# A change to a kernel

A Trainium2 kernel in raw Bass for eight cores. Each change is traced through the code before it is run; then its result is given, and at the end why.

## The inputs

From the reference program:

~~~python
D_MODEL = 1024
BATCH = 16
SEQ = 2048
DEPTH = 1
MEM_LEN = 256
D_S5 = D_MODEL // 2
D_LRU = D_MODEL - D_S5
S5_GROUP = 16
S5_GROUPS = D_S5 // S5_GROUP
S5_STATE = 64
LRU_HEADS = 8
LRU_HEAD_DIM = D_LRU // LRU_HEADS
CONV_WIDTH = 4
LRU_C = 8.0
D_FF = 4 * D_MODEL
CA_HEADS = 4
CA_HEAD_DIM = D_MODEL // CA_HEADS
D_IN = D_S5 + 2 * D_LRU
ALPHA = (2 * DEPTH) ** 0.25
BETA = (8 * DEPTH) ** -0.25
LN_EPS = 1e-5
RMS_EPS = 1e-6
def setup_inputs(seed: int = 0) -> dict:
    key = jax.random.key(seed)
    ks = iter(jax.random.split(key, 48))
    nrm = lambda shape, s: s * jax.random.normal(next(ks), shape, jnp.float32)
    L = DEPTH
    x = jax.random.normal(next(ks), (BATCH, SEQ, D_MODEL), jnp.float32)
    mem = jax.random.normal(next(ks), (BATCH, MEM_LEN, D_MODEL), jnp.float32)
    n = jnp.arange(S5_STATE, dtype=jnp.float32)
    s5_a_re = -0.5 + nrm((L, S5_GROUPS, S5_STATE), 0.01)
    s5_a_im = jnp.pi * n + nrm((L, S5_GROUPS, S5_STATE), 0.01)
    s5_log_dt = jax.random.uniform(next(ks), (L, S5_GROUPS), jnp.float32,
                                   math.log(1e-3), math.log(1e-1))
    u_a = jax.random.uniform(next(ks), (L, D_LRU), jnp.float32, 0.9, 0.999)
    a0 = u_a ** (1.0 / LRU_C)
    lru_lambda = jnp.log(a0) - jnp.log1p(-a0)
    return {
        "x": x,
        "mem": mem,
        "ln_in_g": 1.0 + nrm((D_MODEL,), 0.02),
        "ln_in_b": nrm((D_MODEL,), 0.02),
        "w_in": nrm((L, D_MODEL, D_IN), D_MODEL ** -0.5),
        "s5_a_re": s5_a_re,
        "s5_a_im": s5_a_im,
        "s5_log_dt": s5_log_dt,
        "s5_b_re": nrm((L, S5_GROUPS, S5_STATE, S5_GROUP), (2.0 * S5_GROUP) ** -0.5),
        "s5_b_im": nrm((L, S5_GROUPS, S5_STATE, S5_GROUP), (2.0 * S5_GROUP) ** -0.5),
        "s5_c_re": nrm((L, S5_GROUPS, S5_GROUP, S5_STATE), (2.0 * S5_STATE) ** -0.5),
        "s5_c_im": nrm((L, S5_GROUPS, S5_GROUP, S5_STATE), (2.0 * S5_STATE) ** -0.5),
        "s5_d": nrm((L, S5_GROUPS, S5_GROUP), 1.0),
        "s5_w_glu": nrm((L, D_S5, D_S5), D_S5 ** -0.5),
        "s5_b_glu": nrm((L, D_S5), 0.02),
        "conv_w": nrm((L, CONV_WIDTH, D_LRU), CONV_WIDTH ** -0.5),
        "conv_b": nrm((L, D_LRU), 0.02),
        "lru_w_a": nrm((L, LRU_HEADS, LRU_HEAD_DIM, LRU_HEAD_DIM), LRU_HEAD_DIM ** -0.5),
        "lru_b_a": nrm((L, LRU_HEADS, LRU_HEAD_DIM), 0.02),
        "lru_w_x": nrm((L, LRU_HEADS, LRU_HEAD_DIM, LRU_HEAD_DIM), LRU_HEAD_DIM ** -0.5),
        "lru_b_x": nrm((L, LRU_HEADS, LRU_HEAD_DIM), 0.02),
        "lru_lambda": lru_lambda,
        "g_s5": 1.0 + nrm((L, D_S5), 0.02),
        "g_lru": 1.0 + nrm((L, D_LRU), 0.02),
        "w_mix_out": nrm((L, D_MODEL, D_MODEL), BETA * D_MODEL ** -0.5),
        "ln1_g": 1.0 + nrm((L, D_MODEL), 0.02),
        "ln1_b": nrm((L, D_MODEL), 0.02),
        "mem_ln_g": 1.0 + nrm((L, D_MODEL), 0.02),
        "mem_ln_b": nrm((L, D_MODEL), 0.02),
        "w_q": nrm((L, D_MODEL, D_MODEL), D_MODEL ** -0.5),
        "w_k": nrm((L, D_MODEL, D_MODEL), D_MODEL ** -0.5),
        "w_v": nrm((L, D_MODEL, D_MODEL), BETA * D_MODEL ** -0.5),
        "w_o": nrm((L, D_MODEL, D_MODEL), BETA * D_MODEL ** -0.5),
        "ln2_g": 1.0 + nrm((L, D_MODEL), 0.02),
        "ln2_b": nrm((L, D_MODEL), 0.02),
        "w_ff1": nrm((L, D_MODEL, D_FF), BETA * D_MODEL ** -0.5),
        "w_ff2": nrm((L, D_FF, D_MODEL), BETA * D_FF ** -0.5),
        "ln3_g": 1.0 + nrm((L, D_MODEL), 0.02),
        "ln3_b": nrm((L, D_MODEL), 0.02),
    }
~~~

## The kernel

This version passes the check below. Parts that the changes do not touch are left out, as marked.

~~~python
import math
import numpy as np
import concourse.bass as bass
import concourse.mybir as mybir
from concourse.bass_utils import run_bass_kernel_spmd
F32 = mybir.dt.float32
BF16 = mybir.dt.bfloat16
AF = mybir.ActivationFunctionType
ALU = mybir.AluOpType
NCORES = 8
D = 1024
SEQ = 2048
NTOK = 4096
# ... lines 14 to 16 left out
LN_EPS = 1e-5
RMS_EPS = 1e-6
NT = 512
NCH = NTOK // NT
PI = math.pi
VC = {}
# ... lines 23 to 65 left out
class Count:
# ... lines 67 to 69 left out
    def mark(self, ins):
        self.value += 1
        ins.then_inc(self.sem, 1)
        return self.sem, self.value
# ... lines 74 to 81 left out
def build_program():
    nc = bass.Bass("TRN2", target_bir_lowering=False)
    PE, ACT, DVE, POOL, SP = nc.tensor, nc.scalar, nc.vector, nc.gpsimd, nc.sync
    S = Sems(nc)
# ... lines 86 to 98 left out
    for name, n in [("in", 3), ("k", 2), ("v", 2), ("glu", 1), ("mix", 2), ("q", 2), ("o", 2), ("ff1a", 4), ("ff2a", 4),
                    ("ff1b", 4), ("ff2b", 4)]:
        cols = 2048 if name == "glu" else 4096
        W32[name] = din("w_" + name, [n, 128, cols])
        WBF[name] = nc.dram_tensor("bf_" + name, [n, 128, cols], BF16).ap()
    outT = nc.dram_tensor("outT", [D, NTOK], F32, kind="ExternalOutput").ap()
    xT_v = xT.rearrange("(kt p) n -> p kt n", p=128)
    memT_v = memT.rearrange("(kt p) n -> p kt n", p=128)
    outT_v = outT.rearrange("(kt p) n -> p kt n", p=128)
# ... lines 108 to 111 left out
    bank = [nc.alloc_psum_tensor(f"bank{i}", [128, 512], F32) for i in range(8)]
    ar = Arena(nc, nc.sbuf_base + 31 - (nc.sbuf_base + 31) % 32)
    vecs = ar.new("vecs", [128, NV], F32)
    ones_ln = ar.new("ones_ln", [128, 128], BF16)
# ... lines 116 to 147 left out
    VV = ar.new("VV", [128, 2, D], BF16)
    at_r = ar.at
    R = [ar.new(f"R{i}", [128, 8, NT], F32) for i in range(2)]
    ba = ar.new("ba", [128, 8, NT], BF16)
    bb = ar.new("bb", [128, 8, NT], BF16)
    E = ar.new("E", [128, 4, NT], BF16)
    at_xm = ar.at
    x_mean = ar.new("x_mean", [128, NT], F32)
    x_t = ar.new("x_t", [128, NT], F32)
    h2b = ar.new("h2b", [128, 8, NT], BF16)
    ffb = ar.new("ffb", [128, 16, NT], BF16)
# ... lines 159 to 162 left out
    y_mean = ar.new("y_mean", [128, NT], F32)
    y_t = ar.new("y_t", [128, NT], F32)
# ... lines 165 to 167 left out
    yxb = ar.new("yxb", [128, 4, NT], BF16)
    ar.at = at_xm
    P = [ar.new(f"P{i}", [128, 4, MEM], BF16) for i in range(2)]
    ar.at = at_ysq
    ysq = ar.new("ysq", [128, 8, NT], BF16)
# ... lines 173 to 182 left out
    NX = [(xt, n_xb, UG, hb)] + [(R[1], xb1, sq1, hb1)] + [(xt, n_xb, UG, hb)] * (NCH - 2)
    U = UG[:, 0:4]
# ... lines 185 to 249 left out
    def vc(name, i):
        c = VC[name] + i
        return vecs[:, c:c + 1]
    def periods(f, x, y, z, each):
        live = {"f": f, "x": (step for n in range(NCH) for step in x(n)),
                "y": (step for n in range(NCH) for step in y(n)), "z": (step for n in range(NCH) for step in z(n))}
        for s in FIRST + [s for s in SCHED if s != "z"] + 5 * SCHED + LAST:
            assert next(live[s], "end") != "end", s
            each()
        for s in "fxyz":
            assert next(live[s], "end") == "end", s
    def mixers(f):
        return (step for n in range(1, NCH) for step in f(n))
    def prologue(f, ahead):
        for i, _ in enumerate(f(0)):
            yield i + 1
            if i + 1 in AHEAD:
# ... lines 267 to 272 stand in the diff
    BX = Banks(bank[3:6])
    BY = Banks(bank[0:3])
    def claim(banks, key, sem, value):
        i = banks.n % len(banks.banks)
        banks.n += 1
        if banks.free[i] is not None:
            PE.wait_ge(*banks.free[i])
        banks.free[i] = (S[sem], value)
        banks.table[key] = banks.banks[i]
        return banks.banks[i]
# ... lines 283 to 287 left out
    def landing(kind):
        which = ("cast" if kind == "cast" else "ring") + str(len(landed) % 4)
        loads[which] = loads.get(which, 0) + 1
        landed.append((S[which], 16 * loads[which]))
    def ring_take(name, k, sem, value):
        n = len(tiles)
        if name in ("b", "c"):
            tiles.append(((sc_b if name == "b" else sc_c)[k], name, None, (S[sem], value)))
        elif name in ("k", "v"):
            tiles.append((W32[name][k], "cast", None, (S[sem], value)))
        elif (name, k) in kept:
            tiles.append((WBF[name][k], kept[name, k], None, (S[sem], value)))
        else:
            kept[name, k] = n
            tiles.append((W32[name][k], "cast", WBF[name][k], (S[sem], value)))
        landing(tiles[n][1])
        PE.wait_ge(*landed[n])
# ... lines 305 to 318 stand in the diff
        for step in prologue(pe_f, ahead):
            if step == 13:
                pe_setup_in()
                pe_setup_lags()
            elif step == 18:
                pe_setup_shifts()
            elif step == 25:
                bm = claim(BX, "mm", "m_mean", 2)
                bq = claim(BX, "mq", "m_var", 1)
                stats("m_", 0, bm, bq, m_xb, 1, m_sq, 2)
            elif 34 <= step < 50:
# ... lines 330 to 332 left out
    def pe_setup_in():
        PE.wait_ge(S["d_ident"], 16)
        PE.wait_ge(S["su_G"], 4)
        for q in range(16):
            b = claim(BY, ("T", q), "su_T", q + 1)
            for half in range(2):
                for ri in range(2):
                    c0 = 256 * half + 128 * ri
                    ins = PE.transpose(b[:, c0:c0 + 128], Gall[:, ri, q, half].rearrange("p a b -> p (a b)"), ident[:])
            ins.then_inc(S["su_tr"], 1)
    def pe_setup_lags():
        PE.wait_ge(S["su_F0"], 1)
        for i in range(2):
            b = claim(BY, ("Z", i), "su_zd", i + 1)
            for q8 in range(8):
                q = 8 * i + q8
                for half in range(2):
                    c0 = 64 * q8 + 32 * half
                    for ri in range(2):
                        ins = PE.matmul(b[:, c0:c0 + 32], Gall[:, ri, q, half].rearrange("p a b -> p (a b)"),
                                        F0[:, ri, q, :], start=ri == 0, stop=ri == 1)
            ins.then_inc(S["su_zp"], 1)
    def pe_setup_shifts():
        PE.wait_ge(S["consts"], 3)
        PE.wait_ge(S["su_zd"], 2)
        for j in range(4):
            for i in range(3):
                b = claim(BY, ("W", j, i), "su_w", 3 * j + i + 1)
                for to in range(4):
                    up = (96, 96, 128)[i] - 32 * to
                    ins = PE.matmul(b[:].rearrange("p (q s) -> p q s", q=4)[:, :, 32 * to:32 * to + 32], wide[:, up:up + 128],
                                    Zs[:, 4 * j:4 * j + 4, (1, 0, 0)[i], :], start=True, stop=True)
                ins.then_inc(S["su_wp"], 1)
    kv_w = [None]
    def pe_memory(g):
# ... lines 368 to 372 left out
        for kt in range(8):
            if g < 8:
                w = kv_w[0][:].rearrange("p (g kt c) -> p g kt c", g=4, kt=8)
                ins = PE.matmul(b[:], w[:, g % 4, kt, :], memb[:, kt, :], start=kt == 0, stop=kt == 7)
            else:
                w = kv_w[0][:].rearrange("p (kt c) -> p kt c", kt=8)
                ins = PE.matmul(b[:], memb[:, kt, g % 4 * 128:g % 4 * 128 + 128], w[:, kt, :], start=kt == 0, stop=kt == 7)
        ins.then_inc(S["kv_mm"], 1)
    def pe_linear(banks, key, name, rhs, mm, ev, n0):
        for m in range(W32[name].shape[0] * 4):
# ... lines 383 to 385 left out
            for kt in range(8):
                ins = PE.matmul(b[:], w[:, m % 4, kt, :], rhs(kt), start=kt == 0, stop=kt == 7)
# ... lines 388 to 390 left out
    def pe_states_in(n, j, w):
        b = claim(BF, ("B", n, j), "st_ab", 4 * n + j + 1)
        for kq in range(4):
            for ri in range(2):
                for half in range(2):
                    c0 = 256 * ri + 64 * kq
                    ins = PE.matmul(b[:, c0:c0 + 64], w[:, 4 * (j % 2) + kq, half, ri, :],
                                    U4[:, j, kq, 64 * half:64 * half + 64], start=half == 0, stop=half == 1)
        ins.then_inc(S["st_ps"], 1)
    def pe_states_out(n, j):
# ... lines 401 to 412 left out
        for kq in range(4):
            for half in range(2):
# ... lines 415 to 418 left out
                for ri in range(2):
                    ins = PE.matmul(o, wf[:, kq, half, ri, :], Hprev[:, j, ri, kq, :], start=False, stop=ri == 1)
# ... lines 421 to 426 left out
    def pe_glu(n, w, m0):
        for m in (m0, m0 + 1):
            b = claim(BF, ("g", n, m), "sg", 4 * n + m + 1)
            for kt in range(4):
                ins = PE.matmul(b[:], w[:, kt, m * 128:(m + 1) * 128], U[:, kt, :], start=kt == 0, stop=kt == 3)
# ... lines 432 to 439 left out
    def pe_rms(f, n, sq4):
        b = claim(BF, (f, n), f + "var", n + 1)
        PE.wait_ge(S[f + "sq"], n + 1)
        for t in range(4):
            ins = PE.matmul(b[:], ones_rms[:], sq4[:, t, :], start=t == 0, stop=t == 3)
        ins.then_inc(S[f + "ps"], 1)
    def pe_f(n):
        x, xb, sq, h = NX[n]
# ... lines 448 to 451 left out
        bm = claim(norm_banks(n), ("nm", n), "n_mean", 2 * (n + 1))
        bq = claim(norm_banks(n), ("nq", n), "n_var", n + 1)
        stats("n_", n, bm, bq, xb, n + 1, sq, 2 * (n + 1))
        yield
        for _ in range(4):
# ... lines 457 to 493 left out
        for _ in range(4):
# ... lines 495 to 515 left out
    def pe_scores(n, hd):
        PE.wait_ge(S["q_ev"], 8 * n + 2 * hd + 2)
        for i in range(2):
            b = claim(BX, ("s", n, hd, i), "ex", 16 * n + 4 * hd + 2 * i + 2)
            for tb in (2 * i, 2 * i + 1):
                for kk in range(2):
                    ins = PE.matmul(b[:, 256 * (tb % 2):256 * (tb % 2) + 256], bb[:, 2 * hd + kk, tb * 128:(tb + 1) * 128],
                                    KT[:, 2 * hd + kk, :], start=kk == 0, stop=kk == 1)
            ins.then_inc(S["sc"], 1)
    def pe_probs(n, hd):
# ... lines 526 to 528 left out
        for mt in range(2):
            b = claim(BX, ("t", n, hd, mt), "pt", 8 * n + 2 * hd + mt + 1)
            for tb in range(4):
                ins = PE.matmul(b[:, tb * 128:(tb + 1) * 128], P[hd % 2][:, tb, mt * 128:(mt + 1) * 128], ident_b[:],
                                start=True, stop=True)
            ins.then_inc(S["tr"], 1)
    def pe_x_stats(k):
        bm = claim(BX, ("xm", k), "x_mean", 2 * k + 2)
        bq = claim(BX, ("xq", k), "x_var", k + 1)
        stats("x_", k, bm, bq, E, 4 * (k + 1), bb, 4 * (k + 1))
    def pe_x(n):
# ... lines 540 to 542 left out
        yield from pe_linear(BX, ("mix", n), "mix", lambda kt: YS5[:, kt, :] if kt < 4 else YLRU[:, kt - 4, :], "mix_mm",
# ... lines 544 to 546 left out
        for _ in range(4):
            yield
        PE.wait_ge(S["x_aff"], 16 * n + 8)
        yield from pe_linear(BX, ("q", n), "q", lambda kt: ba[:, kt, :], "q_mm", "q_ev", 8 * n)
# ... lines 551 to 553 left out
        for hd in range(4):
# ... lines 555 to 559 left out
            for dt in range(2):
                b = claim(BX, ("av", n, hd, dt), "attn", 8 * n + 2 * hd + dt + 1)
                for mt in range(2):
                    ins = PE.matmul(b[:], VV[:, mt, (2 * hd + dt) * 128:(2 * hd + dt + 1) * 128], E[:, 2 * (hd % 2) + mt, :],
                                    start=mt == 0, stop=mt == 1)
                ins.then_inc(S["av"], 1)
            yield
        PE.wait_ge(S["attn"], 8 * (n + 1))
        yield from pe_linear(BX, ("o", n), "o", lambda kt: ba[:, kt, :], "o_mm", "o_ev", 8 * n)
        pe_x_stats(2 * n + 1)
        yield
        for _ in range(4):
            yield
    def pe_y(n):
        for hf in range(2):
            if hf == 0:
# ... lines 576 to 581 stand in the diff
                    w = ring_take("ff2" + "ab"[hf], m // 2, "ff2_mm", u + 2)[:].rearrange("p (g kt c) -> p g kt c", g=2, kt=16)
                if m == 0:
                    PE.wait_ge(S["ffb"], 32 * n + 16 * (hf + 1))
                b = claim(BY, ("f2", n, hf, m), "ff2_ev", u + 1)
                for kt in range(16):
                    ins = PE.matmul(b[:], w[:, m % 2, kt, :], ffb[:, kt, :], start=kt == 0, stop=kt == 15)
                ins.then_inc(S["ff2_mm"], 1)
                yield
        bm = claim(BY, ("ym", n), "y_mean", 2 * (n + 1))
# ... lines 591 to 596 stand in the diff
    at = {}
    dve_own = Count(S["dve_own"])
    act_own = Count(S["act_own"])
    def dve_program():
        _k = [0]
# ... lines 602 to 605 left out
        DVE.memset(ones_ln[:], 1.0 / 1024.0)
# ... lines 607 to 619 left out
        ts(ang[:, 1], ang[:, 0], PI / 2, ALU.add)
        c(DVE.tensor_copy(red, ang))
        for k in range(6):
            ts(tmp2, ang, (2 * k + 1) * PI, ALU.is_gt, -2.0 * PI, ALU.mult)
            tt(red, red, tmp2, ALU.add)
        at["n_red"] = nn[0]
        ahead = mixers(dve_f)
        for step in prologue(dve_f, ahead):
# ... lines 628 to 637 left out
            elif step == 23:
                DVE.wait_ge(S["d_memt"], 16)
                DVE.tensor_tensor(out=m_xb[:], in0=memt[:, 0:8:2, :], in1=memt[:, 1:8:2, :], op=ALU.add).then_inc(S["m_xb"], 1)
# ... lines 641 to 647 left out
    def c(ins):
        ins.then_inc(S["su"], 1)
# ... lines 650 to 652 left out
        c(DVE.tensor_tensor(out=out, in0=a, in1=b, op=op))
# ... lines 654 to 659 left out
        DVE.tensor_tensor(out=ta, in0=xr, in1=yr, op=ALU.mult)
        tt(tb, xi, yi, ALU.mult)
        tt(dr, ta, tb, ALU.subtract)
        DVE.tensor_tensor(out=ta, in0=xr, in1=yi, op=ALU.mult)
# ... lines 664 to 669 left out
    def dve_setup_powers():
# ... lines 671 to 692 left out
        c(DVE.reciprocal(out=den, in_=den))
# ... lines 694 to 707 left out
        DVE.tensor_scalar(out=halves[:, 0, :], in0=vecs[:, VC["b_a"]:VC["b_a"] + 4], scalar1=0.5, scalar2=None, op0=ALU.mult)
        DVE.tensor_scalar(out=halves[:, 1, :], in0=vecs[:, VC["b_x"]:VC["b_x"] + 4], scalar1=0.5, scalar2=None, op0=ALU.mult)
        DVE.tensor_scalar(out=halves[:, 2, :], in0=vecs[:, VC["b_glu"]:VC["b_glu"] + 4], scalar1=0.5, scalar2=None,
                          op0=ALU.mult).then_inc(S["consts"], 1)
        DVE.wait_ge(S["su_act"], 6)
        DVE.tensor_scalar(out=halves[:, 3, :], in0=halves[:, 3, :], scalar1=1.0, scalar2=None, op0=ALU.add).then_inc(S["su_cn"], 1)
    def dve_setup_lags():
# ... lines 715 to 717 left out
        DVE.tensor_tensor(out=T1[:], in0=br, in1=xr, op=ALU.mult)
        tt(T2[:], bi, xi, ALU.mult)
        DVE.tensor_tensor(out=T1[:], in0=T1[:], in1=T2[:], op=ALU.subtract).then_inc(S["su_g"], 1)
        DVE.tensor_tensor(out=T3[:], in0=br, in1=xi, op=ALU.mult)
        DVE.wait_ge(S["su_g"], 2)
        tt(T2[:], bi, xr, ALU.mult)
        DVE.tensor_tensor(out=T3[:], in0=T3[:], in1=T2[:], op=ALU.add).then_inc(S["su_g"], 1)
    def dve_setup_out():
# ... lines 726 to 728 left out
        DVE.tensor_scalar(out=halves[:, 3, :], in0=halves[:, 3, :], scalar1=-4.0, scalar2=None, op0=ALU.mult).then_inc(S["su_cn"], 1)
# ... lines 730 to 733 left out
        DVE.tensor_tensor(out=T1[:], in0=cr, in1=xr, op=ALU.mult)
        tt(T2[:], ci, xi, ALU.mult)
        DVE.tensor_tensor(out=T1[:], in0=T1[:], in1=T2[:], op=ALU.add).then_inc(S["su_g"], 1)
        DVE.wait_ge(S["su_G"], 4)
        DVE.tensor_tensor(out=T3[:], in0=ci, in1=xr, op=ALU.mult)
        DVE.wait_ge(S["su_g"], 4)
        tt(T2[:], cr, xi, ALU.mult)
        DVE.tensor_tensor(out=T3[:], in0=T3[:], in1=T2[:], op=ALU.subtract).then_inc(S["su_g"], 1)
    def dve_setup_tables():
# ... lines 743 to 746 left out
        for k in range(6):
            L = 1 << k
            ta, tb = (v[:, i * 512:i * 512 + 16 * L].rearrange("p (q i) -> p q i", i=L) for i in range(2))
            yr, yi = (w[:, :, L - 1:L].to_broadcast([128, 16, L]) for w in (COS, SIN))
            cmul(COS[:, :, L:2 * L], SIN[:, :, L:2 * L], COS[:, :, 0:L], SIN[:, :, 0:L], yr, yi, ta, tb)
        d4 = vecs[96:128, VC["s5_d"]:VC["s5_d"] + 16].unsqueeze(2).to_broadcast([32, 16, 32])
        i4 = ident[96:128, 96:128].unsqueeze(1).to_broadcast([32, 16, 32])
# ... lines 754 to 756 left out
        DVE.tensor_copy(ident_b[:], ident[:]).then_inc(S["consts"], 1)
        tt(DD[96:128], i4, d4, ALU.mult)
    def dve_setup_diagonal():
        for i in range(2):
            DVE.wait_ge(S["su_Z"], i + 1)
# ... lines 762 to 780 stand in the diff
        q = 4 * n + t
        cw = VC["conv_w"] + 4 * t
        DVE.wait_ge(S["l_xc"], q + 1)
        for k in range(3):
            if k:
                DVE.wait_ge(S["l_cv"], 3 * q + k)
            DVE.scalar_tensor_tensor(out=xc[:, t, :], in0=XL[:, t, 1 + k:1 + k + NT], scalar=vecs[:, cw + k:cw + k + 1],
                                     in1=xc[:, t, :], op0=ALU.mult, op1=ALU.add).then_inc(S["l_cv"], 1)
# ... lines 789 to 792 left out
    def dve_states(n, j):
        u = 4 * n + j
        sv = BF["B", n, j][:].rearrange("p (r c) -> p r c", r=2)
        cb = COS[:, 4 * j:4 * j + 4, :].rearrange("p q c -> p (q c)").unsqueeze(1).to_broadcast([128, 2, 256])
        sb = SIN[:, 4 * j:4 * j + 4, :].rearrange("p q c -> p (q c)").unsqueeze(1).to_broadcast([128, 2, 256])
# ... lines 798 to 801 left out
        DVE.tensor_tensor(out=a2, in0=sv, in1=cb, op=ALU.mult)
        DVE.tensor_tensor(out=b2, in0=sv, in1=sb, op=ALU.mult).then_inc(S["st_ab"], 1)
        DVE.wait_ge(S["st_ab"], u + 1)
        DVE.tensor_tensor(out=r2[:, 0, :], in0=a2[:, 0, :], in1=b2[:, 1, :], op=ALU.add)
        DVE.tensor_tensor(out=r2[:, 1, :], in0=a2[:, 1, :], in1=b2[:, 0, :], op=ALU.subtract).then_inc(S["st_r"], 1)
        yield
        DVE.wait_ge(S["st_r"], u + 1)
        for ri in range(2):
            for k in range(4):
                q = 4 * j + k
                DVE.tensor_tensor_scan(out=R_[:, ri, k, :], data0=RHO[:, q:q + 1].to_broadcast([128, 64]), data1=R_[:, ri, k, :],
                                       initial=Hl[:, ri, q:q + 1] if n % 4 else 0.0, op0=ALU.mult,
                                       op1=ALU.add).then_inc(S["st_q"], 1)
# ... lines 815 to 824 left out
        DVE.tensor_tensor(out=a2, in0=r2, in1=cb, op=ALU.mult)
        DVE.tensor_tensor(out=b2, in0=r2, in1=sb, op=ALU.mult).then_inc(S["st_ab2"], 1)
        DVE.wait_ge(S["st_ab2"], u + 1)
        DVE.wait_ge(S["st_h0"], u + 1)
        DVE.tensor_tensor(out=Hprev[:, j, 0, :, 1:64], in0=A_[:, 0, :, 0:63], in1=B_[:, 1, :, 0:63], op=ALU.subtract)
        DVE.tensor_tensor(out=Hprev[:, j, 1, :, 1:64], in0=A_[:, 1, :, 0:63], in1=B_[:, 0, :, 0:63],
                          op=ALU.add).then_inc(S["st_h"], 1)
        DVE.tensor_tensor(out=Hl[:, 0, 4 * j:4 * j + 4], in0=A_[:, 0, :, 63], in1=B_[:, 1, :, 63], op=ALU.subtract)
        DVE.tensor_tensor(out=Hl[:, 1, 4 * j:4 * j + 4], in0=A_[:, 1, :, 63], in1=B_[:, 0, :, 63],
                          op=ALU.add).then_inc(S["st_hl"], 1)
# ... lines 835 to 839 left out
        DVE.scalar_tensor_tensor(out=mu[t % 2][:], in0=aa[t % 2][:], scalar=-1.0, in1=aa[t % 2][:], op0=ALU.mult,
                                 op1=ALU.mult).then_inc(S["l_m1"], 1)
        DVE.wait_ge(S["l_i"], q + 1)
        DVE.scalar_tensor_tensor(out=ig[t % 2][:], in0=ig[t % 2][:], scalar=1.0, in1=xc[:, t, :], op0=ALU.add,
                                 op1=ALU.mult).then_inc(S["l_g1"], 1)
        DVE.wait_ge(S["l_m1"], q + 1)
        DVE.tensor_scalar(out=mu[t % 2][:], in0=mu[t % 2][:], scalar1=1.0, scalar2=1e-18, op0=ALU.add,
                          op1=ALU.max).then_inc(S["l_m2"], 1)
# ... lines 848 to 852 left out
        DVE.tensor_tensor(out=i_[:], in0=i_[:], in1=m_[:], op=ALU.mult).then_inc(S["l_g2"], 1)
# ... lines 854 to 856 left out
        DVE.tensor_tensor_scan(out=m_[:], data0=a_[:], data1=i_[:], initial=hlast[:, t:t + 1] if n % 4 else 0.0,
                               op0=ALU.mult, op1=ALU.add).then_inc(S["l_h"], 1)
        DVE.wait_ge(S["l_h"], q + 1)
        DVE.tensor_tensor(out=l_y32[:, t, :], in0=m_[:], in1=GG[:, t, :], op=ALU.mult).then_inc(S["r_y"], 1)
# ... lines 861 to 868 left out
    def dve_f(n):
        x, xb, sq, h = NX[n]
# ... lines 871 to 876 left out
        DVE.tensor_tensor(out=xb[:, 0:2], in0=x[:, 0:4:2, :], in1=x[:, 1:4:2, :], op=ALU.add)
# ... lines 878 to 880 left out
        DVE.tensor_tensor(out=xb[:, 2:4], in0=x[:, 4:8:2, :], in1=x[:, 5:8:2, :], op=ALU.add).then_inc(S["n_xb"], 1)
# ... lines 882 to 886 left out
        for _ in range(7):
# ... lines 888 to 921 left out
        DVE.tensor_scalar(out=g_rs[:], in0=BF["g_", n][:], scalar1=4.0 * RMS_EPS, scalar2=None, op0=ALU.add).then_inc(S["g_var"], 1)
# ... lines 923 to 943 left out
        DVE.tensor_scalar(out=l_rs[:], in0=BF["r_", n][:], scalar1=RMS_EPS, scalar2=None, op0=ALU.add).then_inc(S["r_var"], 1)
# ... lines 945 to 951 left out
    def dve_residual(n, key, mm, ev, h):
        r = R[n % 2]
        for m in range(8):
            DVE.wait_ge(S[mm], 8 * n + m + 1)
            DVE.wait_ge(S[h], 8 * n + m + 1)
            DVE.scalar_tensor_tensor(out=r[:, m, :], in0=r[:, m, :], scalar=ALPHA, in1=BX[key, n, m][:], op0=ALU.mult,
                                     op1=ALU.add).then_inc(S[ev], 1)
            if m % 2:
                DVE.wait_ge(S[ev], 8 * n + m + 1)
                DVE.tensor_tensor(out=E[:, m // 2, :], in0=r[:, m - 1, :], in1=r[:, m, :], op=ALU.add).then_inc(S["x_xb"], 1)
# ... lines 962 to 969 left out
    def dve_weights(n, hd):
        DVE.wait_ge(S["ex"], 16 * n + 4 * hd + 4)
        DVE.wait_ge(*dve_own.mark(DVE.reciprocal(out=s_rec[:, hd % 2, :], in_=s_sum[:, hd % 2, :])))
# ... lines 973 to 975 left out
    def dve_x(n):
# ... lines 977 to 982 left out
        yield from dve_residual(n, "mix", "mix_mm", "mix_ev", "h0")
# ... lines 984 to 986 left out
        yield from dve_norm("x_", 2 * n, BX["xq", 2 * n], r, x_mean, x_t)
        for _ in range(4):
# ... lines 989 to 1000 left out
        yield from dve_residual(n, "o", "o_mm", "o_ev", "h1")
# ... lines 1002 to 1004 left out
        yield from dve_norm("x_", 2 * n + 1, BX["xq", 2 * n + 1], r, x_mean, x_t)
    def dve_y(n):
        r = R[n % 2]
        for hf in range(2):
            for m in range(16):
                u = 32 * n + 16 * hf + m
                DVE.wait_ge(S["relu"], u + 1)
                if m == 0 and (n or hf):
                    DVE.wait_ge(S["ff2_mm"], 16 * n + 8 * hf)
# ... lines 1014 to 1019 stand in the diff
                DVE.wait_ge(S["ff2_mm"], u + 1)
                if hf == 0:
                    DVE.wait_ge(S["h2"], 8 * n + m + 1)
                    DVE.scalar_tensor_tensor(out=r[:, m, :], in0=r[:, m, :], scalar=ALPHA, in1=b[:], op0=ALU.mult,
                                             op1=ALU.add).then_inc(S["ff2_ev"], 1)
                else:
                    DVE.wait_ge(S["ff2_ev"], 16 * n + m + 1)
                    DVE.tensor_tensor(out=r[:, m, :], in0=r[:, m, :], in1=b[:], op=ALU.add).then_inc(S["ff2_ev"], 1)
                    if m % 2:
                        DVE.wait_ge(S["ff2_ev"], u + 1)
                        if m == 1:
                            DVE.wait_ge(S["ffb"], 32 * (n + 1))
                        DVE.tensor_tensor(out=yxb[:, m // 2, :], in0=r[:, m - 1, :], in1=r[:, m, :],
# ... lines 1033 to 1042 stand in the diff
        cn = halves[:, 3, :]
        ACT.wait_ge(S["d_sl"], 16)
        ACT.activation(at["dt"], sl[:, 2, :], AF.Exp).then_inc(S["su_act"], 1)
        ACT.wait_ge(S["su"], at["n_are"])
        ACT.activation(at["mag"], at["are"], AF.Exp).then_inc(S["su_act"], 1)
        ACT.activation(RHO[:], at["are"], AF.Exp, scale=8.0).then_inc(S["su_act"], 1)
        ACT.activation(at["irho"], at["are"], AF.Exp, scale=-8.0).then_inc(S["su_act"], 1)
# ... lines 1050 to 1054 left out
        ACT.activation(cn, lamv, AF.Exp, scale=-1.0).then_inc(S["su_act"], 1)
        ahead = mixers(act_f)
        for step in prologue(act_f, ahead):
            if step == 2:
                act_zero(W4F[:].rearrange("p q h r s -> p (q h r s)"), 8192)
            elif step == 3:
                act_setup_powers()
            elif step == 7:
                ACT.wait_ge(S["su_cn"], 1)
                ACT.activation(cn, cn, AF.Ln).then_inc(S["su_act"], 1)
            elif step == 9:
                act_setup_lags(0)
            elif step == 11:
                act_setup_lags(1)
            elif step == 13:
                for q in range(16):
                    ACT.wait_ge(S["su_tr"], q + 1)
                    ACT.activation(W4B[:, q].rearrange("p a b c -> p (a b c)"), BY["T", q][:], AF.Copy).then_inc(S["su_T"], 1)
            elif step == 14:
                act_setup_out()
            elif step == 16:
                for i in range(2):
                    ACT.wait_ge(S["su_zp"], i + 1)
                    ACT.activation(Zs[:, 8 * i:8 * i + 8].rearrange("p a b c -> p (a b c)"), BY["Z", i][:],
                                   AF.Copy).then_inc(S["su_Z"], 1)
            elif step == 18:
                for j in range(4):
                    for i in range(3):
                        ACT.wait_ge(S["su_wp"], 3 * j + i + 1)
                        ACT.activation(W4K[:, 4 * j:4 * j + 4, i, :], BY["W", j, i][:].rearrange("p (q s) -> p q s", q=4),
                                       AF.Copy).then_inc(S["su_w"], 1)
            elif step == 23:
# ... lines 1087 to 1089 left out
                for h in range(2):
                    ACT.activation(m_sq[:, 4 * h:4 * h + 4, :], memt[:, 4 * h:4 * h + 4, :], AF.Square).then_inc(S["m_sq"], 1)
# ... lines 1092 to 1095 left out
            elif step == 31:
                ACT.wait_ge(S["c_ps"], 4)
                ACT.wait_ge(S["d_scc"], 128)
                act_affine("m_", 0, 0, memb, memt, "mem_g", "mem_b")
            elif step == 33:
                act_affine("m_", 0, 1, memb, memt, "mem_g", "mem_b")
            elif step >= 35:
                act_memory(step - 35)
        periods(ahead, act_x, act_y, act_z, lambda: None)
    def act_zero(out, n):
        ACT.activation(out, zero[:].to_broadcast([128, n]), AF.Copy).then_inc(S["su_z"], 1)
    def act_setup_powers():
        ACT.wait_ge(S["su_g"], 1)
        for h in range(2):
            for tl in range(4):
                ACT.activation(LA[:, :, :, 4 * h + tl], LP[:, :, :, 7 - 2 * tl - h], AF.Copy).then_inc(S["su_act"], 1)
    def act_setup_lags(ri):
        ACT.wait_ge(S["su_z"], 1)
        ACT.wait_ge(S["su_g"], ri + 2)
        for g in range(2):
            rows = slice(64 * g, 64 * g + 64)
            ACT.activation(Gall[rows, ri].rearrange("p q h t c -> p (q h t) c")[:, :, 16 * g:16 * g + 16],
                           (T1, T3)[ri][rows].rearrange("p q t c -> p (q t) c"), AF.Copy).then_inc(S["su_G"], 1)
    def act_setup_out():
        ACT.wait_ge(S["su_z"], 2)
        for ri, t in ((0, T1), (1, T3)):
            ACT.wait_ge(S["su_g"], ri + 4)
            for g in range(2):
                rows = slice(64 * g, 64 * g + 64)
                ACT.activation(W4F[rows, :, :, ri, :].rearrange("p q h (t c) -> p (q h) t c", t=4)[:, :, :, 16 * g:16 * g + 16],
                               t[rows].rearrange("p q (h t) c -> p (q h) t c", h=2), AF.Copy).then_inc(S["su_G"], 1)
    def act_memory(g):
        ACT.wait_ge(S["kv_mm"], g + 1)
        if g < 8:
            ACT.activation(KTm[:, :, g, :], BX["kv", g][:].rearrange("p (s c) -> p s c", s=2), AF.Copy).then_inc(S["kv_ev"], 1)
# ... lines 1131 to 1151 stand in the diff
            ACT.activation(xc[:, t, :], XL[:, t, 4:4 + NT], AF.Identity, bias=vc("conv_b", t),
                           scale=vecs[:, VC["conv_w"] + 4 * t + 3:VC["conv_w"] + 4 * t + 4]).then_inc(S["l_xc"], 1)
    def act_gates(n, k):
        if n == 0 and k == 0:
            ACT.wait_ge(S["su_cn"], 2)
        for t in (2 * k, 2 * k + 1):
# ... lines 1158 to 1163 left out
            ACT.activation(aa[t % 2][:], BF["lr", n, t][:], AF.Tanh, bias=halves[:, 0, t:t + 1], scale=0.5).then_inc(S["l_r"], 1)
            ACT.wait_ge(S["l_pi"], q + 1)
            ACT.activation(ig[t % 2][:], BF["li", n, t][:], AF.Tanh, bias=halves[:, 1, t:t + 1], scale=0.5).then_inc(S["l_i"], 1)
    def act_decay(n, k):
        for t in (2 * k, 2 * k + 1):
            ACT.wait_ge(S["l_r"], 4 * n + t + 1)
            ACT.activation(aa[t % 2][:], aa[t % 2][:], AF.Exp, bias=halves[:, 3, t:t + 1],
                           scale=halves[:, 3, t:t + 1]).then_inc(S["l_a"], 1)
    def act_factor(n, k):
        for t in (2 * k, 2 * k + 1):
            ACT.wait_ge(S["l_m2"], 4 * n + t + 1)
            ACT.activation(mu[t % 2][:], mu[t % 2][:], AF.Ln, scale=0.25).then_inc(S["l_ml"], 1)
        for t in (2 * k, 2 * k + 1):
            ACT.wait_ge(S["l_ml"], 4 * n + t + 1)
            ACT.activation(mu[t % 2][:], mu[t % 2][:], AF.Exp, scale=0.5).then_inc(S["l_mu"], 1)
    def act_glu(n, m0):
        for m in (m0, m0 + 1):
# ... lines 1181 to 1187 left out
            ACT.activation(sg[m % 2][:], BF["g", n, m][:], AF.Tanh, bias=halves[:, 2, m:m + 1], scale=0.5).then_inc(S["sg"], 1)
    def act_rms_square(f, n, y, sq4):
        ACT.wait_ge(S[f + "y"], 4 * (n + 1))
        ACT.activation(sq4, y[:], AF.Square).then_inc(S[f + "sq"], 1)
# ... lines 1192 to 1194 left out
    def act_f(n):
        x, xb, sq, hn = NX[n]
# ... lines 1197 to 1199 left out
        for h in range(2):
# ... lines 1201 to 1204 left out
            ACT.activation(sq[:, 4 * h:4 * h + 4, :], x[:, 4 * h:4 * h + 4, :], AF.Square).then_inc(S["n_sq"], 1)
# ... lines 1206 to 1243 left out
        for _ in range(10):
# ... lines 1245 to 1302 left out
    def act_exp(n, hd):
        if hd >= 2:
            ACT.wait_ge(S["tr"], 8 * n + 2 * hd - 2)
        for tb in range(4):
            ACT.wait_ge(S["mx"], 8 * n + 2 * hd + tb // 2 + 1)
            ACT.activation(P[hd % 2][:, tb, :], BX["s", n, hd, tb // 2][:, 256 * (tb % 2):256 * (tb % 2) + 256], AF.Exp,
                           bias=s_max[:, hd % 2, tb:tb + 1], accum_out=s_sum[:, hd % 2, tb:tb + 1]).then_inc(S["ex"], 1)
    def act_x(n):
# ... lines 1311 to 1317 left out
        for m in range(8):
            ACT.wait_ge(S["q_mm"], 8 * n + m + 1)
            ACT.activation(bb[:, m, :], BX["q", n, m][:], AF.Copy, scale=0.0625).then_inc(S["q_ev"], 1)
# ... lines 1321 to 1324 left out
        for hd in range(4):
            for mt in range(2):
# ... lines 1327 to 1330 left out
                ACT.activation(E[:, 2 * (hd % 2) + mt, :], BX["t", n, hd, mt][:], AF.Copy).then_inc(S["pt"], 1)
# ... lines 1332 to 1334 left out
            for dt in range(2):
                ACT.wait_ge(S["av"], 8 * n + 2 * hd + dt + 1)
                ACT.activation(ba[:, 2 * hd + dt, :], BX["av", n, hd, dt][:], AF.Copy).then_inc(S["attn"], 1)
            yield
        yield from act_square_pairs(n, "o_ev")
        if n:
            ACT.wait_ge(S["ff1_mm"], 32 * n)
        yield from act_x_norm(n, 2 * n + 1, h2b, "ln2_g", "ln2_b")
    def act_y(n):
        r = R[n % 2]
        for hf in range(2):
            for m in range(16):
                u = 32 * n + 16 * hf + m
                ACT.wait_ge(S["ff1_mm"], u + 1)
                if m == 0 and hf == 0 and n:
                    ACT.wait_ge(S["y_pm"], n)
                if u > 1:
                    ACT.wait_ge(S["ffb"], u - 1)
# ... lines 1353 to 1358 stand in the diff
                        ACT.wait_ge(S["y_nrm"], 2 * n)
                    ACT.wait_ge(S["ff2_ev"], 16 * n + 8 + m + 1)
                    ACT.activation(ysq[:, m - 1:m + 1, :], r[:, m - 1:m + 1, :], AF.Square).then_inc(S["y_sq"], 1)
# ... lines 1362 to 1369 stand in the diff
        yield
        yield
        act_affine("y_", n, 1, r, r, "ln3_g", "ln3_b")
        yield
        yield
# ... lines 1375 to 1391 left out
    def pool_program():
        def first(n):
# ... lines 1394 to 1398 left out
        for n in range(4):
            first(n)
# ... lines 1401 to 1412 left out
        for _ in range(9):
# ... lines 1414 to 1421 left out
        for _ in range(21):
# ... lines 1423 to 1428 left out
        for _ in range(20):
# ... lines 1430 to 1432 left out
        for kt in range(8):
# ... lines 1434 to 1443 left out
        for _ in range(10):
            yield
        pool_affine(n, "x_aff", 16 * n, "ln1_g", "ln1_b", "h1")
        for _ in range(21):
# ... lines 1448 to 1451 left out
        for _ in range(33):
            yield
    def pool_z(n):
        for _ in range(5):
# ... lines 1456 to 1478 left out
    def sp_program():
        SP.dma_start(out=sl[:], in_=s5sl_d).then_inc(S["d_sl"], 16)
        SP.dma_start(out=bsl[:], in_=bsl_d).then_inc(S["d_bsl"], 16)
        SP.dma_start(out=vecs[:], in_=vecs_d).then_inc(S["d_vecs"], 16)
        SP.dma_start(out=csl[:], in_=csl_d).then_inc(S["d_csl"], 16)
        sp_input(0, 0)
        sp_input(0, 1)
        SP.dma_start(out=ident[:], in_=ident_d).then_inc(S["d_ident"], 16)
        SP.dma_start(out=F0[:], in_=cpad_d).then_inc(S["d_cpad"], 16)
        fills["sp"] = 4
        ahead = mixers(sp_f)
        for step in prologue(sp_f, ahead):
# ... lines 1491 to 1494 left out
            elif step == 16:
                SP.wait_ge(S["su_zp"], 2)
                SP.dma_start(out=R[1][:], in_=xT_v[:, :, NT:2 * NT]).then_inc(S["d_x1"], 16)
            elif step == 17:
                sp_setup_lags()
            elif step == 36:
                SP.wait_ge(S["m_aff"], 8)
                sp_reload(0)
            elif step == 50:
                SP.wait_ge(S["kv_ev"], 16)
                for s in range(2):
                    SP.dma_start(out=sc_kv[s][:, 0:2048], in_=KTm[:, s].rearrange("p a b -> p (a b)")).then_inc(S["d_kvs"], 16)
                    SP.dma_start(out=sc_kv[s][:, 2048:4096], in_=VVm[:, s].rearrange("p a b -> p (a b)")).then_inc(S["d_kvs"], 16)
                SP.wait_ge(S["d_kvs"], 64)
                SP.wait_ge(S["d_scb"], 32)
# ... lines 1510 to 1517 stand in the diff
        for j in range(4):
            SP.dma_start(out=sc_c[j][:, 0:2048],
                         in_=W4F[:, 4 * j:4 * j + 4].rearrange("p a b c d -> p (a b c d)")).then_inc(S["d_scc"], 16)
            SP.dma_start(out=sc_c[j][:, 2048:3584],
                         in_=W4K[:, 4 * j:4 * j + 4].rearrange("p a b c -> p (a b c)")).then_inc(S["d_scc"], 16)
    def sp_input(n, h):
        SP.dma_start(out=xt[:, 4 * h:4 * h + 4, :], in_=xT_v[:, 4 * h:4 * h + 4, n * NT:(n + 1) * NT]).then_inc(S[f"d_xt{h}"], 16)
    def sp_f(n):
        for _ in range(7):
# ... lines 1527 to 1530 left out
        for _ in range(37):
            yield
        if 1 < n + 1 < NCH:
            SP.wait_ge(S["l_g1"], 4 * (n + 1))
            sp_input(n + 1, 0)
        for _ in range(5):
            yield
        if 1 < n + 1 < NCH:
# ... lines 1539 to 1541 left out
    def sp_reload(n):
        SP.wait_ge(S["d_zs"], zs(n))
        for h in range(2):
            if n >= 2:
                SP.wait_ge(S[f"d_out{h}"], 16 * (n - 1))
            SP.dma_start(out=R[n % 2][:, 4 * h:4 * h + 4, :].rearrange("p a b -> p (a b)"),
                         in_=sc_z[n % 2][:, 2048 * h:2048 * h + 2048]).then_inc(S[f"d_zl{h}"], 16)
    def sp_x(n):
# ... lines 1550 to 1552 left out
            else:
                SP.wait_ge(S["in_mm"], 24)
            SP.dma_start(out=KT[:].rearrange("p a b -> p (a b)"), in_=sc_kv[n // 4][:, 0:2048]).then_inc(S["d_kv"], 16)
            SP.dma_start(out=VV[:].rearrange("p a b -> p (a b)"), in_=sc_kv[n // 4][:, 2048:4096]).then_inc(S["d_kv"], 16)
        if n > 1:
            sp_reload(n)
# ... lines 1559 to 1579 stand in the diff
    for n, tile in enumerate(tiles):
        row = list(kept_before[-1])
        row[n % 4] += tile[1] == "cast" and tile[2] is not None
        kept_before.append(row)
    dve_program()
    act_program()
# ... lines 1586 to 1671 left out
~~~

## The check

Each version is built for the chip and then run in the instruction-level simulator with its race detector on. The run must end, and the outputs must be finite and agree with the reference within bounds. A version can fail by a data race, a semaphore race, a deadlock, NaN or inf, wrong values, a read of memory that it has not written, or a refusal by the build. The simulator fills memory that was never written with NaN and refuses most reads of bytes that still belong to an earlier tile.

## Change 1, to the kernel above

~~~diff
--- before.py
+++ after.py
@@ -267,6 +267,8 @@
                 next(ahead)
     def zs(n):
         return 16 * (n + 1 if n < 1 else n)
+    def y_halves(i):
+        return i // 4, i % 4, slice(i // 4 * NT // 2, (i // 4 + 1) * NT // 2)
     def norm_banks(n):
         return BX if n == 1 else BF
     BF = Banks(bank[6:8])
@@ -305,14 +307,15 @@
         return ring[n % 4]
     def pe_used():
         used.append(len(tiles))
-    def stats(f, k, bm, bq, xb, nxb, sq, nsq):
+    def stats(f, k, bm, bq, xb, nxb, sq, nsq, cols=slice(0, NT)):
+        w = cols.stop - cols.start
         PE.wait_ge(S[f + "xb"], nxb)
         for i in range(4):
-            ins = PE.matmul(bm[:], ones_ln[:], xb[:, i, :], start=i == 0, stop=i == 3)
+            ins = PE.matmul(bm[:, 0:w], ones_ln[:], xb[:, i, cols], start=i == 0, stop=i == 3)
         ins.then_inc(S[f + "pm"], 1)
         PE.wait_ge(S[f + "sq"], nsq)
         for i in range(8):
-            ins = PE.matmul(bq[:], ones_ln[:], sq[:, i, :], start=i == 0, stop=i == 7)
+            ins = PE.matmul(bq[:, 0:w], ones_ln[:], sq[:, i, cols], start=i == 0, stop=i == 7)
         ins.then_inc(S[f + "pq"], 1)
     def pe_program():
         ahead = mixers(pe_f)
@@ -576,6 +579,9 @@
                 PE.wait_ge(S["x_aff"], 16 * n + 16)
             yield from pe_linear(BY, ("f1", n, hf), "ff1" + "ab"[hf], lambda kt: h2b[:, kt, :], "ff1_mm", "relu",
                                  32 * n + 16 * hf)
+            if hf == 1 and n == NCH - 1:
+                yield from pe_y_last()
+                return
             for m in range(8):
                 u = 16 * n + 8 * hf + m
                 if m % 2 == 0:
@@ -591,6 +597,29 @@
         bq = claim(BY, ("yq", n), "y_var", n + 1)
         stats("y_", n, bm, bq, yxb, 4 * (n + 1), ysq, 4 * (n + 1))
         yield
+    def pe_y_last():
+        n = NCH - 1
+        PE.wait_ge(S["ffb"], 32 * n + 32)
+        ws = []
+        for i in range(8):
+            th, p, cols = y_halves(i)
+            if i == 5:
+                pe_y_stats(0)
+            if th == 0:
+                ws.append(ring_take("ff2b", p, "ff2_mm", 16 * n + 16 + 2 * p + 2)[:].rearrange("p (g kt c) -> p g kt c", g=2, kt=16))
+            for m in (2 * p, 2 * p + 1):
+                b = claim(BY, ("f2", n, 1, m, th), "ff2_ev", 16 * n + 8 + 8 * th + m + 1)
+                for kt in range(16):
+                    ins = PE.matmul(b[:, 0:NT // 2], ws[p][:, m % 2, kt, :], ffb[:, kt, cols], start=kt == 0, stop=kt == 15)
+                ins.then_inc(S["ff2_mm"], 1)
+            yield
+        pe_y_stats(1)
+        yield
+    def pe_y_stats(th):
+        k = NCH - 1 + th
+        bm = claim(BY, ("ym", k), "y_mean", 2 * (k + 1))
+        bq = claim(BY, ("yq", k), "y_var", k + 1)
+        stats("y_", k, bm, bq, yxb, 4 * (k + 1), ysq, 4 * (k + 1), y_halves(4 * th)[2])
     def pe_z(n):
         for _ in range(5):
             yield
@@ -762,19 +791,20 @@
             zb = BY["Z", i][96:128, :].rearrange("p (q h c) -> p q h c", q=8, h=2)
             DVE.tensor_tensor(out=Zs[96:128, 8 * i:8 * i + 8, 1, :], in0=zb[:, :, 1, :], in1=DD[96:128, 8 * i:8 * i + 8, :],
                               op=ALU.add).then_inc(S["su_zd"], 1)
-    def dve_norm(f, k, bq, r, mean, t):
+    def dve_norm(f, k, bq, r, mean, t, cols=slice(0, NT)):
         DVE.wait_ge(S[f + "mean"], 2 * k + 2)
         DVE.wait_ge(S[f + "pq"], k + 1)
-        DVE.scalar_tensor_tensor(out=t[:], in0=bq[:], scalar=LN_EPS, in1=t[:], op0=ALU.add,
+        w = cols.stop - cols.start
+        DVE.scalar_tensor_tensor(out=t[:, cols], in0=bq[:, 0:w], scalar=LN_EPS, in1=t[:, cols], op0=ALU.add,
                                  op1=ALU.subtract).then_inc(S[f + "var"], 1)
         for h in range(2):
-            rh = r[:, 4 * h:4 * h + 4, :]
-            centred = dve_own.mark(DVE.tensor_tensor(out=rh, in0=rh, in1=mean[:].unsqueeze(1).to_broadcast([128, 4, NT]),
+            rh = r[:, 4 * h:4 * h + 4, cols]
+            centred = dve_own.mark(DVE.tensor_tensor(out=rh, in0=rh, in1=mean[:, cols].unsqueeze(1).to_broadcast([128, 4, w]),
                                                      op=ALU.subtract))
             yield
             DVE.wait_ge(S[f + "rstd"], k + 1)
             DVE.wait_ge(*centred)
-            DVE.tensor_tensor(out=rh, in0=rh, in1=t[:].unsqueeze(1).to_broadcast([128, 4, NT]),
+            DVE.tensor_tensor(out=rh, in0=rh, in1=t[:, cols].unsqueeze(1).to_broadcast([128, 4, w]),
                               op=ALU.mult).then_inc(S[f + "nrm"], 1)
             yield
     def dve_conv(n, t):
@@ -1014,6 +1044,9 @@
                 DVE.tensor_tensor(out=ffb[:, m, :], in0=rl[m % 2][:], in1=rl[m % 2][:], op=ALU.mult).then_inc(S["ffb"], 1)
                 if m % 2:
                     yield
+            if hf == 1 and n == NCH - 1:
+                yield from dve_y_last()
+                return
             for m in range(8):
                 u = 16 * n + 8 * hf + m
                 b = BY["f2", n, hf, m]
@@ -1033,10 +1066,43 @@
                                           op=ALU.add).then_inc(S["y_xb"], 1)
                 yield
         yield
+    def dve_y_last():
+        n = NCH - 1
+        r = R[n % 2]
+        norm = None
+        for i in range(8):
+            th, p, cols = y_halves(i)
+            if i > 5:
+                next(norm)
+            for m in (2 * p, 2 * p + 1):
+                u = 16 * n + 8 + 8 * th + m
+                DVE.wait_ge(S["ff2_mm"], u + 1)
+                DVE.wait_ge(S["ff2_ev"], 16 * n + m + 1)
+                DVE.tensor_tensor(out=r[:, m, cols], in0=r[:, m, cols], in1=BY["f2", n, 1, m, th][:, 0:NT // 2],
+                                  op=ALU.add).then_inc(S["ff2_ev"], 1)
+            DVE.wait_ge(S["ff2_ev"], u + 1)
+            if i == 0:
+                DVE.wait_ge(S["ffb"], 32 * (n + 1))
+            DVE.tensor_tensor(out=yxb[:, p, cols], in0=r[:, 2 * p, cols], in1=r[:, 2 * p + 1, cols],
+                              op=ALU.add).then_inc(S["y_xb"], 1)
+            if i == 5:
+                norm = dve_y_norm(0)
+                next(norm)
+            yield
+        next(norm)
+        yield
+    def dve_y_norm(th):
+        k = NCH - 1 + th
+        DVE.wait_ge(S["y_sq"], 4 * (k + 1))
+        DVE.wait_ge(S["y_xb"], 4 * (k + 1))
+        return dve_norm("y_", k, BY["yq", k], R[(NCH - 1) % 2], y_mean, y_t, y_halves(4 * th)[2])
     def dve_z(n):
-        DVE.wait_ge(S["y_sq"], 4 * (n + 1))
-        DVE.wait_ge(S["y_xb"], 4 * (n + 1))
-        yield from dve_norm("y_", n, BY["yq", n], R[n % 2], y_mean, y_t)
+        if n == NCH - 1:
+            yield from dve_y_norm(1)
+        else:
+            DVE.wait_ge(S["y_sq"], 4 * (n + 1))
+            DVE.wait_ge(S["y_xb"], 4 * (n + 1))
+            yield from dve_norm("y_", n, BY["yq", n], R[n % 2], y_mean, y_t)
         yield
     def act_program():
         lamv = vecs[:, VC["lam"]:VC["lam"] + 4]
@@ -1131,21 +1197,22 @@
         else:
             hc, t = divmod(g - 8, 4)
             ACT.activation(VVm[:, t // 2, t % 2, hc * 512:hc * 512 + 512], BX["kv", g][:], AF.Copy).then_inc(S["kv_ev"], 1)
-    def act_mean(f, k, bm, mean, t):
+    def act_mean(f, k, bm, mean, t, cols=slice(0, NT)):
         ACT.wait_ge(S[f + "pm"], k + 1)
         if mean is y_mean:
             ACT.wait_ge(S["y_pq"], k + 1)
-        ACT.activation(mean[:], bm[:], AF.Copy).then_inc(S[f + "mean"], 1)
+        w = cols.stop - cols.start
+        ACT.activation(mean[:, cols], bm[:, 0:w], AF.Copy).then_inc(S[f + "mean"], 1)
         ACT.wait_ge(S[f + "pq"], k + 1)
-        ACT.activation(t[:], bm[:], AF.Square).then_inc(S[f + "mean"], 1)
-    def act_rstd(f, k, t):
+        ACT.activation(t[:, cols], bm[:, 0:w], AF.Square).then_inc(S[f + "mean"], 1)
+    def act_rstd(f, k, t, cols=slice(0, NT)):
         ACT.wait_ge(S[f + "var"], k + 1)
-        ACT.wait_ge(*act_own.mark(ACT.activation(t[:], t[:], AF.Ln)))
-        ACT.activation(t[:], t[:], AF.Exp, scale=-0.5).then_inc(S[f + "rstd"], 1)
-    def act_affine(f, k, h, dst, r, gname, bname):
+        ACT.wait_ge(*act_own.mark(ACT.activation(t[:, cols], t[:, cols], AF.Ln)))
+        ACT.activation(t[:, cols], t[:, cols], AF.Exp, scale=-0.5).then_inc(S[f + "rstd"], 1)
+    def act_affine(f, k, h, dst, r, gname, bname, cols=slice(0, NT)):
         ACT.wait_ge(S[f + "nrm"], 2 * k + h + 1)
         for kt in range(4 * h, 4 * h + 4):
-            ACT.activation(dst[:, kt, :], r[:, kt, :], AF.Identity, bias=vc(bname, kt),
+            ACT.activation(dst[:, kt, cols], r[:, kt, cols], AF.Identity, bias=vc(bname, kt),
                            scale=vc(gname, kt)).then_inc(S[f + "aff"], 1)
     def act_taps(n, k):
         for t in (2 * k, 2 * k + 1):
@@ -1353,6 +1420,9 @@
                 ACT.activation(rl[m % 2][:], BY["f1", n, hf, m][:], AF.Relu).then_inc(S["relu"], 1)
                 if m % 2:
                     yield
+            if hf == 1 and n == NCH - 1:
+                yield from act_y_last()
+                return
             for m in range(8):
                 if hf == 1 and m % 2:
                     if m == 1 and n:
@@ -1362,8 +1432,36 @@
                 yield
         act_mean("y_", n, BY["ym", n], y_mean, y_t)
         yield
+    def act_y_last():
+        n = NCH - 1
+        r = R[n % 2]
+        ACT.wait_ge(S["y_nrm"], 2 * n)
+        first = y_halves(0)[2]
+        for i in range(8):
+            th, p, cols = y_halves(i)
+            if i == 5:
+                act_mean("y_", n, BY["ym", n], y_mean, y_t, first)
+            elif i == 6:
+                act_rstd("y_", n, y_t, first)
+            ACT.wait_ge(S["ff2_ev"], 16 * n + 8 + 8 * th + 2 * p + 2)
+            ACT.activation(ysq[:, 2 * p:2 * p + 2, cols], r[:, 2 * p:2 * p + 2, cols], AF.Square).then_inc(S["y_sq"], 1)
+            if i == 7:
+                act_affine("y_", n, 0, r, r, "ln3_g", "ln3_b", first)
+            yield
+        act_mean("y_", n + 1, BY["ym", n + 1], y_mean, y_t, y_halves(4)[2])
+        act_affine("y_", n, 1, r, r, "ln3_g", "ln3_b", first)
+        yield
     def act_z(n):
         r = R[n % 2]
+        if n == NCH - 1:
+            second = y_halves(4)[2]
+            act_rstd("y_", n + 1, y_t, second)
+            yield
+            for h in range(2):
+                act_affine("y_", n + 1, h, r, r, "ln3_g", "ln3_b", second)
+                yield
+                yield
+            return
         act_rstd("y_", n, y_t)
         yield
         act_affine("y_", n, 0, r, r, "ln3_g", "ln3_b")
@@ -1510,8 +1608,8 @@
                 SP.wait_ge(S["d_scc"], 128)
             sp_top_up()
         periods(ahead, sp_x, sp_y, sp_z, sp_top_up)
-        SP.wait_ge(S["d_out0"], 16 * NCH)
-        SP.wait_ge(S["d_out1"], 16 * NCH)
+        SP.wait_ge(S["d_out0"], 16 * (NCH + 1))
+        SP.wait_ge(S["d_out1"], 16 * (NCH + 1))
     def sp_setup_lags():
         SP.wait_ge(S["su_G"], 8)
         SP.wait_ge(S["su_w"], 12)
@@ -1559,21 +1657,26 @@
         for _ in range(32):
             yield
     def sp_y(n):
-        for _ in range(33):
-            yield
-    def sp_out(n, h):
-        SP.wait_ge(S["y_aff"], 8 * n + 4 * h + 4)
+        for _ in range(32):
+            yield
         if n == NCH - 1:
-            SP.wait_ge(S[f"d_out{h}"], 16 * n)
-        SP.dma_start(out=outT_v[:, 4 * h:4 * h + 4, n * NT:(n + 1) * NT],
-                     in_=R[n % 2][:, 4 * h:4 * h + 4, :]).then_inc(S[f"d_out{h}"], 16)
+            sp_out(n, 0, n, y_halves(0)[2])
+            sp_out(n, 1, n, y_halves(0)[2])
+        yield
+    def sp_out(n, h, k, cols):
+        SP.wait_ge(S["y_aff"], 8 * k + 4 * h + 4)
+        if k >= NCH - 1:
+            SP.wait_ge(S[f"d_out{h}"], 16 * k)
+        SP.dma_start(out=outT_v[:, 4 * h:4 * h + 4, n * NT + cols.start:n * NT + cols.stop],
+                     in_=R[n % 2][:, 4 * h:4 * h + 4, cols]).then_inc(S[f"d_out{h}"], 16)
     def sp_z(n):
-        yield
-        yield
-        sp_out(n, 0)
-        yield
-        yield
-        sp_out(n, 1)
+        k, cols = (n + 1, y_halves(4)[2]) if n == NCH - 1 else (n, slice(0, NT))
+        yield
+        yield
+        sp_out(n, 0, k, cols)
+        yield
+        yield
+        sp_out(n, 1, k, cols)
         yield
     pe_program()
     kept_before = [[0, 0, 0, 0]]
~~~

### Trace

1. Hunks, in order.
 - `y_halves(i)`: new helper giving half, pair and column slice.
 - `stats`: gains `cols`; touches banks `bm`, `bq`, and `f`pm/`f`pq.
 - `pe_y`, `pe_y_last`, `pe_y_stats`: the last `ff2b` pass splits into two column halves; BY banks, ring tiles, `ff2_mm`, `y_pm`, `y_pq`.
 - `dve_norm`: gains `cols`; `y_mean`, `y_t`, `R`.
 - `dve_y_last`, `dve_y_norm`, `dve_z`: `ff2_ev`, `yxb`, `y_xb`, `y_var`, `y_nrm`.
 - `act_mean`, `act_rstd`, `act_affine`: gain `cols`.
 - `act_y_last`, `act_z`: `ysq`, `y_sq`, `y_mean`, `y_t`, `y_aff`.
 - SP: `d_out0/1`, final waits, a half output at the end of `sp_y(7)`.

2. Slices. NCH = 8, so n = 7. `i // 4 * NT // 2` gives 0 for i 0..3 and 256 for i 4..7. The slices are 0:256 and 256:512, and p is 0..3 in each half. This closes.

3. Step counts. The old PE tail yielded 8 times, then once after the stats; the new one yields 8 times and once. DVE and ACT also give 8 + 1. SP gives 32 + 1, as before. The `periods` asserts stay met. `act_z` gives 1 + 2·2 = 5, `dve_z` 4 + 1 = 5, and `sp_z` keeps its 5.

4. Ring tiles. Four `ff2b` tiles are held at once in the ring, which has four slots (`ring[n % 4]`). The release value is `16n+16+2p+2`. `ff2_mm` enters at 120, the first half takes it to 128 and the second to 136. Pair p of the second half ends at 128+2p+2, which equals the release value. Does another tile need a slot meanwhile? `pe_y` waits `x_aff >= 16n+16`, so x(7) is already past, and `ff2b` is the last weight of y(7). This closes. The top-up code is left out.

5. PSUM claims. BY has three banks. At i = 5 `pe_y_stats(0)` claims `bm`, then `bq`. Pair 5's first claim takes the third bank; its second takes `bm`'s and waits `y_mean >= 16`. ACT raises that at its own i = 5, before it waits for pair 5's `ff2_ev`. Pair 6 first takes `bq`'s bank and waits `y_var >= 8`, which DVE raises at the end of its i = 5. No cycle is present. The `ff2_ev` release values 16n+8+8·th+m+1 follow DVE's order, ending at 136.

6. Other counts. `y_sq` and `y_xb` go 28 → 32 → 36, matching 4(k+1) for k = 7, 8. `y_nrm` goes 14 → 16 → 18, and `y_aff` 56 → 64 → 72. `d_out` goes 112 → 128 → 144, matching `16 * (NCH + 1)`. DVE's four `next(norm)` calls produce centre 0 (i = 5), scale 0 (i = 6), centre 1 (i = 7) and scale 1 after the loop. `act_affine` waits for 15 and 16, which those calls give. The counting closes.

7. Do the two halves share bytes through the arena? `ysq` is allocated after `ar.at = at_ysq`, so it lies over earlier buffers. The definition of `at_ysq` is left out. Two printed waits bear on what it covers.
 - `if mean is y_mean: ACT.wait_ge(S["y_pq"], k + 1)` stands before the write of `y_mean`. `y_pq` says that PE has finished reading `ysq`. The x norm, whose squares are in `bb`, has no such wait before writing `x_mean`.
 - `ACT.wait_ge(S["y_nrm"], 2 * n)` stands immediately before the first `ysq` write. It says that DVE has finished with the previous chunk's `y_mean` and `y_t`.
 Together they are the two directions of a reuse: `ysq` lies over `y_mean` and `y_t`. The sizes permit it: `ysq` has 8·512·2 = 8192 bytes, and the two f32 buffers 2048 each. The overlay is inferred from these waits.

8. Lifetimes before the change. All four squares are written, PE reads all of `ysq`, and only after `y_pq` are `y_mean` and `y_t` written. The next `ysq` write waits for DVE's final scaling. The two uses never overlap in time.

9. Lifetimes after the change. ACT at i = 4 writes `ysq[:, 0:2, 256:512]`. At i = 5 it runs `act_mean("y_", n, ..., first)`, writing `y_mean[:, 0:256]` and `y_t[:, 0:256]`. It then writes more of `ysq`: rows 2,3 at i = 5, rows 4,5 at i = 6, rows 6,7 at i = 7, columns 256:512. Does splitting columns keep the overlay apart? No. One `ysq` row is 1024 bytes, and 256 f32 elements of `y_mean` are also 1024 bytes. A half mean therefore covers a full `ysq` row's bytes, including that row's second half.

10. One possible placement: `y_mean` at `ysq` byte 0 and `y_t` at byte 2048. The half `y_mean` takes bytes 0..1023, and row 0's second half is 512..1023: ACT's mean destroys a square from i = 4 that `pe_y_stats(1)` has yet to read. The half `y_t` takes bytes 2048..3071, and row 2's second half is 2560..3071. ACT's square at i = 5 writes those bytes after waiting only for `ff2_ev >= 16n+8+8+2·1+2`, which is 132. DVE raises that, then issues the `yxb` add, then `dve_y_norm(0)`, whose first instruction reads and writes `y_t[:, 0:256]`. Nothing makes DVE wait for that square: `y_sq >= 32` is met at i = 3. Nothing makes ACT wait for DVE's `y_var` before the square either. The accesses are unordered.

11. Another placement: `y_mean` and `y_t` under rows 4..7. ACT at i = 6 writes rows 4,5 after pair 6's `ff2_ev`; DVE at i = 7 centres the second half of the rows with `y_mean[:, 0:256]`, with no wait on those squares. ACT at i = 7 writes rows 6,7, while DVE's last scaling after the loop still reads `y_t[:, 0:256]`. Again nothing orders the pairs, so this finding does not need the exact offset.

12. Remaining places. `yxb` keeps its `ffb >= 32(n+1)` wait at i = 0. The first-half centring in `R` waits for `y_sq` and `y_xb` at 32, and later squares and adds use the other columns. New operands are f32 or bf16 slices in legal memories; each matmul output is 256 f32 columns, inside one bank, as the Trainium skill's PSUM page requires. SP's early outputs wait for `y_aff` 60 and 64. These close.

13. Weighing. Banks, counts and ring releases hold. The early first-half norm makes `y_mean` and `y_t` live while `ysq` is still being filled, and the old waits indicate that they share bytes. Corrupted values would follow too, but under either placement considered an unordered ACT write against a DVE access is met before the outputs are compared. The forecast is a data race. The remaining doubt is the unseen address of `at_ysq`.

Verdict before the run: it fails with a data race (chance of passing: 14 in 100).

### Result

The version failed with a data race.

~~~text
RaceCondition: Single-core race (core 0)
READ(y_mean_47_89) without proper synchronization with prior op WRITE(ysq_52_94) which is Activation instruction #1552, but this READ is only synchronized with Activation instructions through #1551.
Prior Instruction I-19380 : ACT Activation out=[dt.bfloat16@ysq_52_94_set+2304:[[4096, 128], [512, 2], [1, 256]]] in=[dt.float32@R1_36_78_set+2304:[[4096, 128], [512, 2], [1, 256]], 0, 1, 0] func=ActivationFunctionType.Square  update:S[y_sq]++1
Current Instruction I-16044 : DVE TensorTensor out=[dt.float32@R1_36_78_set+2048:[[4096, 128], [512, 4], [1, 256]]] in=[dt.float32@R1_36_78_set+2048:[[4096, 128], [512, 4], [1, 256]], dt.float32@y_mean_47_89_set:[[512, 128], [0, 4], [1, 256]]] op=AluOpType.subtract  update:S[dve_own]++1
~~~

## Why change 1 failed

Another version passed the same check. Against the failing version (the hunks that bear on the fault; one other is left out):

~~~diff
--- before.py
+++ after.py
@@ -1095,7 +1095,7 @@
         k = NCH - 1 + th
         DVE.wait_ge(S["y_sq"], 4 * (k + 1))
         DVE.wait_ge(S["y_xb"], 4 * (k + 1))
-        return dve_norm("y_", k, BY["yq", k], R[(NCH - 1) % 2], y_mean, y_t, y_halves(4 * th)[2])
+        return dve_norm("y_", k, BY["yq", k], R[(NCH - 1) % 2], x_mean, x_t, y_halves(4 * th)[2])
     def dve_z(n):
         if n == NCH - 1:
             yield from dve_y_norm(1)
@@ -1440,22 +1440,22 @@
         for i in range(8):
             th, p, cols = y_halves(i)
             if i == 5:
-                act_mean("y_", n, BY["ym", n], y_mean, y_t, first)
+                act_mean("y_", n, BY["ym", n], x_mean, x_t, first)
             elif i == 6:
-                act_rstd("y_", n, y_t, first)
+                act_rstd("y_", n, x_t, first)
             ACT.wait_ge(S["ff2_ev"], 16 * n + 8 + 8 * th + 2 * p + 2)
             ACT.activation(ysq[:, 2 * p:2 * p + 2, cols], r[:, 2 * p:2 * p + 2, cols], AF.Square).then_inc(S["y_sq"], 1)
             if i == 7:
                 act_affine("y_", n, 0, r, r, "ln3_g", "ln3_b", first)
             yield
-        act_mean("y_", n + 1, BY["ym", n + 1], y_mean, y_t, y_halves(4)[2])
+        act_mean("y_", n + 1, BY["ym", n + 1], x_mean, x_t, y_halves(4)[2])
         act_affine("y_", n, 1, r, r, "ln3_g", "ln3_b", first)
         yield
     def act_z(n):
         r = R[n % 2]
         if n == NCH - 1:
             second = y_halves(4)[2]
-            act_rstd("y_", n + 1, y_t, second)
+            act_rstd("y_", n + 1, x_t, second)
             yield
             for h in range(2):
                 act_affine("y_", n + 1, h, r, r, "ln3_g", "ln3_b", second)
~~~

`ysq` lies over the bytes of `y_mean`: the message pairs a write of `ysq_52_94` with a read of `y_mean_47_89`. Element offset 2304 is row 4 plus 256 columns, so I-19380 is ACT's square at i = 6, rows 4 and 5, columns 256:512. I-16044 writes `R1` from offset 2048, row 4: it is the second centring of the first-half norm, issued by DVE at i = 7.

DVE's latest wait on ACT that covers this is `y_rstd`, raised by the `Exp` of `act_rstd` at i = 6. The square follows it on ACT, which fits #1551 and #1552. The square waits only for `ff2_ev` at 112+8+8+4+2 = 134, which DVE raises before that centring. Nothing orders the two.

Before the change, `y_pq` held the mean until all of `ysq` had been read, and `y_nrm` held the next squares. Now `y_pq` at 8 covers only the first half.

Using `x_mean` and `x_t` in `dve_y_norm`, `act_y_last` and `act_z` takes the statistics off those bytes, which cures it. That the new buffers are free then is likely: their release is partly in left-out lines. The Trainium skill's overview calls unsynchronised access to the same memory a real hazard, and a square landing first overwrites part of the mean, so a chip can be harmed too (not run).

The trace in hindsight. The forecast was right. Step 11 decided it: its "ACT at i = 6 writes rows 4,5" against the centring at i = 7 is the reported pair. Steps 7, 10 and 11 rested on an inferred overlay, since the address `at_ysq` is left out; the result settles that `ysq` covers `y_mean` in rows 4 or 5, and so not step 10's placement at byte 0. One false detail in step 7: the `y_nrm` wait stands "immediately before the first `ysq` write", yet `ACT.wait_ge(S["ff2_ev"], ...)` lies between. The conclusion there is unaffected. The suspected `y_t` overlap is not named by the message; the passing version uses `x_t` instead.

To carry over. When a stage is split so that its first part's results live while its second part's inputs are still being written, check every pair of buffers that share bytes, and see whether the old wait guarding the reuse now covers only the first part.
